# A change to a kernel

A Trainium2 kernel in Tile. Each change is traced through the code before it is run; then its result is given, and at the end why.

## The inputs

From the reference program:

~~~python
D_MODEL = 1024
BATCH = 1
SEQ = 512
DEPTH = 1
SSM_GROUP_CH = 16
SSM_WIDTH = D_MODEL // 2
SSM_GROUPS = SSM_WIDTH // SSM_GROUP_CH
SSM_STATE = 64
DT_MIN = 1e-3
DT_MAX = 1e-1
GMLP_WIDTH = D_MODEL // 2
GMLP_HEADS = 8
GMLP_HEAD_DIM = GMLP_WIDTH // GMLP_HEADS
CHUNK = 128
PROJ_WIDTH = SSM_WIDTH + 2 * GMLP_WIDTH + 2 * D_MODEL
N_EXPERTS = 32
TOP_K = 4
D_EXPERT = D_MODEL
SWIGLU_LIMIT = 7.0
SWIGLU_ALPHA = 1.702
ROUTE_BLOCK = 128
N_MOD = 6
EPS = 1e-6
kernel_name = 'hybrid_s5_gmlp_moe_block'
_first_inputs = setup_inputs
_narrow_inputs = setup_inputs
~~~

The reference program's inputs, by name, type and shape:

~~~text
x: float32 [1, 512, 1024]
c: float32 [1, 1024]
ada_w: float32 [1, 1024, 6144]
ada_b: float32 [1, 6144]
norm1_g: float32 [1, 1024]
w_in: float32 [1, 1024, 3584]
ssm_a_re: float32 [1, 32, 64]
ssm_a_im: float32 [1, 32, 64]
ssm_log_dt: float32 [1, 32]
ssm_b_re: float32 [1, 32, 64, 16]
ssm_b_im: float32 [1, 32, 64, 16]
ssm_c_re: float32 [1, 32, 16, 64]
ssm_c_im: float32 [1, 32, 16, 64]
ssm_d: float32 [1, 512]
ssm_glu_w: float32 [1, 512, 512]
ssm_glu_b: float32 [1, 512]
w_branch_a: float32 [1, 512, 1024]
gmlp_ln_g: float32 [1, 512]
gmlp_ln_b: float32 [1, 512]
gmlp_ws: float32 [1, 8, 128, 128]
gmlp_bs: float32 [1, 8, 128]
w_branch_b: float32 [1, 512, 1024]
w_out: float32 [1, 1024, 1024]
norm2_g: float32 [1, 1024]
router_w: float32 [1, 1024, 32]
router_b: float32 [1, 32]
moe_w_in: float32 [1, 32, 1024, 2048]
moe_b_in: float32 [1, 32, 2048]
moe_w_out: float32 [1, 32, 1024, 1024]
moe_b_out: float32 [1, 32, 1024]
final_g: float32 [1024]
~~~

## The kernel

This version passes the check below. Parts that the changes do not touch are left out, as marked.

~~~python
import math
from contextlib import ExitStack, nullcontext
import concourse.bass as bass
import concourse.tile as tile
from concourse import mybir
from concourse.bass import ds
from concourse._compat import with_exitstack
F32 = mybir.dt.float32
F32R = mybir.dt.float32r
BF16 = mybir.dt.bfloat16
I32 = mybir.dt.int32
U32 = mybir.dt.uint32
AF = mybir.ActivationFunctionType
OP = mybir.AluOpType
MAGIC = 12582912.0
TWO_PI_A = 6.28125
TWO_PI_B = 0.0019350051879882812
TWO_PI_C = 2.0 * math.pi - TWO_PI_A - TWO_PI_B
INV_TWO_PI = 1.0 / (2.0 * math.pi)
LN2_A = 0.693359375
LN2_B = math.log(2.0) - LN2_A
EPS = 1e-6
RSQRT_MAGIC = 1597463007.0
S, D = 512, 1024
NE, TOPK, DE = 32, 4, 1024
SLOT = 32
NBMAX = S // SLOT
LIMIT, ALPHA = 7.0, 1.702
def dap(src, offset, dims):
    return bass.AP(tensor=src.tensor, offset=src.offset + offset, ap=dims)
@with_exitstack
def tile_hybrid_block(ctx: ExitStack, tc: tile.TileContext, x, c, ada_w, ada_b, norm1_g, w_in,
# ... lines 33 to 37 left out
    v, sc, pe, gp = nc.vector, nc.scalar, nc.tensor, nc.gpsimd
    PS = bass.MemoryType.PSUM
    const = ctx.enter_context(tc.tile_pool(name="const", bufs=1))
    big = ctx.enter_context(tc.tile_pool(name="big", bufs=nh))
    dram = ctx.enter_context(tc.tile_pool(name="dram", bufs=1, space=bass.MemoryType.DRAM))
    front = ExitStack()
    sm = front.enter_context(tc.tile_pool(name="sm", bufs=1))
    sst = ExitStack()
    ssm = sst.enter_context(tc.tile_pool(name="ssm", bufs=1, side="right"))
    wst = ExitStack()
    wsp = wst.enter_context(tc.tile_pool(name="wsp", bufs=3))
    psg = front.enter_context(tc.tile_pool(name="psg", bufs=4, space=PS))
    psm = front.enter_context(tc.tile_pool(name="psm", bufs=4, space=PS))
    def H(shape, dt=F32, name="h"):
        return big.tile(shape, dt, tag="H", name=name)
    def G():
        return psg.tile([128, 512], F32, tag="g", name="g")
    def M():
        return psm.tile([128, 512], F32, tag="m", name="m")
    def dump(name, ap):
        if dbg is not None and name in dbg:
            gp.dma_start(dbg[name], ap)
    jp = sm.tile([128, 128], I32, name="jp")
    gp.iota(jp, pattern=[[1, 128]], base=0, channel_multiplier=-1)
    ident = const.tile([128, 128], F32, name="ident")
    v.tensor_scalar(ident, jp, 0.0, None, op0=OP.is_equal)
    halfpi = const.tile([128, 1], F32, name="halfpi")
    v.memset(halfpi, math.pi / 2)
    iota_c = sm.tile([128, 128], F32, name="iota_c")
    gp.iota(iota_c, pattern=[[1, 128]], base=0, channel_multiplier=0,
            allow_small_or_imprecise_dtypes=True)
    cR = sm.tile([8, 128], F32, name="cR")
    nc.sync.dma_start(cR, dap(c, 0, [[128, 8], [1, 128]]))
    def quarter_rows(src, offset, eng):
        t = wsp.tile([128, 256], F32, tag="rb", bufs=3, name="rb")
        for q in range(4):
            eng.dma_start(t[32 * q:32 * q + 32, :], dap(src, offset + 256 * q, [[0, 32], [1, 256]]))
        return t
# ... lines 76 to 78 left out
    def ada_load(vec):
        t = []
        for kk in range(4):
            w = H([128, 2, 1024], name="adaw")
            nc.sync.dma_start(w, dap(ada_w, 2 * kk * 128 * 6144 + vec * 1024,
                                     [[6144, 128], [128 * 6144, 2], [1, 1024]]))
            t.append(w)
        return t
# ... lines 87 to 102 left out
    def wload(src, width, k0, nk, col):
        w = H([128, nk, 512], name="wraw")
        nc.sync.dma_start(w, dap(src, k0 * 128 * width + col,
                                 [[width, 128], [128 * width, nk], [1, 512]]))
        return w
    def wloads(src, width, K, col):
        return [wload(src, width, k0, 4, col) for k0 in range(0, K, 4)]
    raw_in = [wloads(w_in, 3584, 8, 512 * g) for g in range(3)]
    rt = ssm.tile([128, 128], F32, name="rt")
    v.memset(rt, 0.0)
    sml = ssm.tile([128, 34], F32, name="sml")
# ... lines 114 to 123 left out
    def rsqrt_of(dst, ms, pool, n):
        t = pool.tile([128, n], F32, tag="rs_t", bufs=2, name="rs_t")
        u = pool.tile([128, n], F32, tag="rs_u", bufs=2, name="rs_u")
        v.tensor_scalar(t, ms, EPS, None, op0=OP.add)
        v.tensor_scalar(dst.bitcast(I32), t.bitcast(I32), -0.5, RSQRT_MAGIC, op0=OP.mult, op1=OP.add)
        for _ in range(3):
            v.tensor_mul(u, dst, dst)
            v.tensor_mul(u, u, t)
            v.tensor_scalar(u, u, -0.5, 1.5, op0=OP.mult, op1=OP.add)
            v.tensor_mul(dst, dst, u)
    ssq8, ssq = sm.tile([128, 2, 4], F32, name="ssq8"), sm.tile([128, 4], F32, name="ssq")
# ... lines 135 to 139 left out
    rstd1 = sm.tile([128, 4], F32, name="rstd1")
# ... lines 141 to 144 left out
    def split(dst_hi, dst_lo, src, lo=v):
        sc.activation(dst_hi, src, AF.Copy)
        lo.tensor_sub(dst_lo, src, dst_hi)
    def tt(shape, name):
        return ssm.tile([128] + list(shape), F32, name=name)
# ... lines 150 to 154 left out
    keep = sm.tile([128, 12], F32, name="keep")
# ... lines 156 to 172 left out
    ki = ssm.tile([128, 16], I32, name="ki")
# ... lines 174 to 179 left out
    def reduce_angle(dst, src, kt):
        v.tensor_scalar(kt, src, INV_TWO_PI, MAGIC, op0=OP.mult, op1=OP.add)
        v.tensor_scalar(kt, kt, MAGIC, None, op0=OP.subtract)
        v.scalar_tensor_tensor(dst, kt, -TWO_PI_A, src, op0=OP.mult, op1=OP.add)
        v.scalar_tensor_tensor(dst, kt, -TWO_PI_B, dst, op0=OP.mult, op1=OP.add)
        v.scalar_tensor_tensor(dst, kt, -TWO_PI_C, dst, op0=OP.mult, op1=OP.add)
        v.tensor_scalar(dst, dst, -math.pi, math.pi, op0=OP.max, op1=OP.min)
# ... lines 187 to 200 left out
    sc.activation(sh, r1, AF.Sin, scale=0.5)
    sc.activation(t2, r1, AF.Abs)
    sc.activation(cs, t2, AF.Sin, scale=-1.0, bias=halfpi)
    LB = tt([2, 4, 16], "LB")
    LC = tt([2, 4, 16], "LC")
# ... lines 206 to 209 left out
    def cmul(dr, di, ar, ai, br, bi, p, q):
        v.tensor_mul(p, ar, br)
        v.tensor_mul(q, ai, bi)
        v.tensor_sub(dr, p, q)
        v.tensor_mul(p, ar, bi)
        v.tensor_mul(q, ai, br)
        v.tensor_add(di, p, q)
# ... lines 217 to 239 left out
    CB = tt([2, 4, 16], "CB")
# ... lines 241 to 256 left out
    cT = sm.tile([128, 8], F32, name="cT")
    sc.activation(cT, cps[:, 0:8], AF.Silu)
    cTr = sm.tile([128, 8, 32], F32, name="cTr")
    v.tensor_copy(cTr, cT.unsqueeze(2).to_broadcast([128, 8, 32]))
    def ada_vec(vec, w):
        ps = M()
        for k in range(8):
            for q in range(4):
                pe.matmul(ps[32 * q:32 * q + 32, 0:256], cTr[:, k, :],
                          w[k // 2][:, k % 2, 256 * q:256 * q + 256], start=(k == 0), stop=(k == 7))
        return ps
    def to_cols(row, name):
        ps = M()
        for j in range(2):
            pe.transpose(ps[:, 128 * j:128 * j + 128], row[:, 128 * j:128 * j + 128], ident)
        col = sm.tile([128, 8], F32, name=name)
        v.tensor_copy(col.rearrange("p (q j) -> p q j", j=2),
                      ps[:, 0:256].rearrange("p (j q r) -> p q j r", j=2, q=4)[:, :, :, 0])
        return col
    with tc.high_priority():
        rv = wsp.tile([128, 512], F32, tag="t2", bufs=2, name="rv")[:, 0:256]
        ps = ada_vec(1, ada1)
        v.scalar_tensor_tensor(rv, ps[:, 0:256], 1.0, r_b1, op0=OP.add, op1=OP.add)
        rv1 = wsp.tile([128, 512], F32, tag="t2", bufs=2, name="rv")[:, 0:256]
        v.tensor_mul(rv1, rv, r_g1)
        a1 = to_cols(rv1, "a1")
        rv = wsp.tile([128, 512], F32, tag="t2", bufs=2, name="rv")[:, 0:256]
        ps = ada_vec(0, ada0)
# ... lines 285 to 288 left out
        for k in range(8):
# ... lines 290 to 293 left out
            h32 = wsp.tile([128, 512], F32, tag="t2", bufs=2, name="h32")
# ... lines 295 to 299 left out
    def product_steps(acts, channel_major, evac, raws, lo=v, stagger=0):
        K2 = len(acts) // 2
        ps = [G() for _ in range(4)]
        ws = []
        def step(kp, m):
            whi, wlo = ws[kp]
            ms = slice(128 * m, 128 * m + 128)
            for kk in range(2):
                k = 2 * kp + kk
                ahi, alo = acts[k]
                if channel_major:
                    trips = [(whi[:, kk, ms], ahi), (whi[:, kk, ms], alo), (wlo[:, kk, ms], ahi)]
                else:
                    trips = [(ahi[:, ms], whi[:, kk, :]), (ahi[:, ms], wlo[:, kk, :]),
                             (alo[:, ms], whi[:, kk, :])]
                for n, (l, r) in enumerate(trips):
                    pe.matmul(ps[m], l, r, start=(k == 0 and n == 0), stop=(k == 2 * K2 - 1 and n == 2))
        for kp in range(K2):
            raw = raws[kp // 2][:, 2 * (kp % 2):2 * (kp % 2) + 2, :]
            whi = wsp.tile([128, 2, 512], F32R, tag="whi", name="whi")
            wlo = wsp.tile([128, 2, 512], F32R, tag="wlo", name="wlo")
            split(whi, wlo, raw, lo)
            ws.append((whi, wlo))
            if kp < K2 - stagger:
                for m in range(4):
                    step(kp, m)
                    if kp == K2 - 1:
                        evac(m, ps[m])
                    elif stagger:
                        yield kp, m
                if not stagger:
                    yield kp, 3
        for m in range(4 if stagger else 0):
            for kp in range(K2 - stagger, K2):
                step(kp, m)
                if kp == K2 - 1:
                    evac(m, ps[m])
                yield kp, m
    def product(src, width, col, acts, channel_major, evac, raws=None, lo=v):
        for _ in product_steps(acts, channel_major, evac, raws or wloads(src, width, len(acts), col), lo):
            pass
    us = dram.tile([512, 4, 128], F32, name="us")
    zs = dram.tile([512, 4, 128], F32, name="zs")
    def evac_u(m, ps):
        t = wsp.tile([128, 4, 128], F32, tag="t2", bufs=2, name="uT")
        sc.activation(t, ps.rearrange("p (c t) -> p t c", t=4), AF.Copy)
        gp.dma_start(us[128 * m:128 * m + 128], t)
    product(w_in, 3584, 0, hT, True, evac_u, raws=raw_in[0])
    for a in range(2):
        ps = M()
# ... lines 350 to 353 left out
        for h in range(2):
            sc.activation(csel[64 * h:64 * h + 64, a], pv[64 * h:64 * h + 64, :, h, :], AF.Copy)
    def expand(dre, dim, coef, xre, xim, tmp, k0, neg):
        def cc(i):
            return coef[:, i, :, k0:k0 + 4].rearrange("p t k -> p k t").unsqueeze(3).to_broadcast([128, 4, 4, 16])
        def xx(a_):
            return a_[:, k0:k0 + 4].unsqueeze(2).to_broadcast([128, 4, 4, 16])
        re, im, p, q = [tmp[:, n].rearrange("p (k t h) -> p k t h", k=4, t=4) for n in range(4)]
        v.tensor_mul(p, cc(0), xx(xre))
        gp.tensor_mul(q, cc(1), xx(xim))
        v.tensor_sub(re, p, q)
        v.tensor_mul(p, cc(0), xx(xim))
        gp.tensor_mul(q, cc(1), xx(xre))
        if neg:
            v.scalar_tensor_tensor(im, p, -1.0, q, op0=OP.mult, op1=OP.subtract)
        else:
            v.tensor_add(im, p, q)
        for d, s_ in ((dre, re), (dim, im)):
            gp.memset(d, 0.0)
            for g in range(2):
                dv = d.rearrange("p k (t g h) -> p k t g h", t=4, g=2)
                sc.activation(dv[64 * g:64 * g + 64, :, :, g, :], s_[64 * g:64 * g + 64], AF.Copy)
    v.tensor_scalar(cneg, csel[:, 1], -1.0, None, op0=OP.mult)
    kps = psm.tile([128, 512], F32, tag="m", name="kps")
    BT = [H([128, 16, 128], name="BT") for _ in range(2)]
    for qd in range(4):
# ... lines 380 to 383 left out
        for j in range(4):
            pr = 4 * qd + j
            pe.matmul(kps[:, 16 * pr:16 * pr + 16], Be[0][:, j], csel[:, 0, pr], start=True, stop=False)
            pe.matmul(kps[:, 16 * pr:16 * pr + 16], Be[1][:, j], cneg[:, pr], start=False, stop=True)
        for a_ in range(2):
            ps = M()
            for j in range(4):
                pe.transpose(ps[:, 128 * j:128 * j + 128], Be[a_][:, j], ident)
            sc.activation(BT[a_][:, 4 * qd:4 * qd + 4].rearrange("p a b -> p (a b)"), ps, AF.Copy)
    pidx = ssm.tile([128, 4], F32, name="pidx")
    pi = sm.tile([128, 2], I32, name="pi")
# ... lines 395 to 399 left out
    for g in range(2):
        v.tensor_scalar(km[:, :, g], kps[:, 0:256].rearrange("p (k h) -> p k h", h=16),
                        pidx[:, g:g + 1], None, op0=OP.mult)
    v.tensor_mul(kd[96:128], ident[96:128, 96:128].unsqueeze(1).to_broadcast([32, 16, 32]),
                 d_c[96:128].unsqueeze(2).to_broadcast([32, 16, 32]))
    kmv = km.rearrange("p k g h -> p k (g h)")
    v.tensor_add(kmv[96:128], kmv[96:128], kd[96:128])
    IM = H([128, 16, 4, 32], name="IM")
# ... lines 408 to 410 left out
    CC = [H([128, 16, 128], name="CC") for _ in range(2)]
    for qd in range(4):
        ex = H([128, 2, 4, 256], name="ex")
        qs = slice(4 * qd, 4 * qd + 4)
        expand(CC[0][:, qs], CC[1][:, qs], LC, csel[:, 0], csel[:, 1], ex[:, 1], 4 * qd, True)
    ct, st = H([128, 16, 128], name="ct"), H([128, 16, 128], name="st")
    icb = iota_c.unsqueeze(1).to_broadcast([128, 16, 128])
    gp.tensor_mul(ct, ph.unsqueeze(2).to_broadcast([128, 16, 128]), icb)
    v.tensor_scalar(ct, ct, MAGIC, MAGIC, op0=OP.add, op1=OP.subtract)
    for pr in range(16):
        v.scalar_tensor_tensor(st[:, pr], iota_c, phh[:, pr:pr + 1], ct[:, pr], op0=OP.mult, op1=OP.subtract)
        v.scalar_tensor_tensor(st[:, pr], iota_c, phl[:, pr:pr + 1], st[:, pr], op0=OP.mult, op1=OP.add)
    v.tensor_scalar(st, st, -0.5, 0.5, op0=OP.max, op1=OP.min)
    sc.activation(ct, st, AF.Abs)
    sc.activation(ct, ct, AF.Sin, scale=-6.2831845, bias=halfpi)
    sc.activation(st, st, AF.Sin, scale=6.2831845)
    dump("IM", IM)
    dump("BT0", BT[0])
# ... lines 429 to 435 left out
    U = H([128, 16, 128], name="U")
# ... lines 437 to 440 left out
    for qd in range(4):
# ... lines 442 to 456 left out
        for a in range(2):
            for j in range(4):
                js = slice(128 * j, 128 * j + 128)
                v.tensor_tensor_scan(wk[:, 2 + a, js], e4[:, k0 + j:k0 + j + 1].to_broadcast([128, 128]),
                                     wk[:, a, js], 0.0, op0=OP.mult, op1=OP.add)
        ss = wsp.tile([128, 2, 4, 129], F32, tag="ss", bufs=1, name="ss")
        v.memset(ss[:, :, :, 0:1], 0.0)
# ... lines 464 to 473 left out
        ps = M()
# ... lines 475 to 493 left out
    sig = {}
    def gate(g, half, lo):
        sig[g, half] = t = H([128, 4, 512], name="sig")
        product(w_in, 3584, 1536 + 1024 * g + 512 * half, hT, True,
                lambda m, ps, t=t: sc.activation(t[:, m], ps, AF.Sigmoid), lo=lo)
    rows4 = dram.tile([4, 1024], F32, name="rows4")
    def ada_row(vec, r, col=None):
        rb_ = quarter_rows(ada_b, 1024 * vec, gp)
        ps = ada_vec(vec, ada_load(vec))
        rv = wsp.tile([128, 512], F32, tag="t2", bufs=2, name="rv")[:, 0:256]
        if vec == 4:
            g2_ = quarter_rows(norm2_g, 0, gp)
            v.scalar_tensor_tensor(rv, ps[:, 0:256], 1.0, rb_, op0=OP.add, op1=OP.add)
            v.tensor_mul(rv, rv, g2_)
        else:
            v.tensor_add(rv, ps[:, 0:256], rb_)
        gp.dma_start(dap(rows4, 1024 * r, [[256, 4], [1, 256]]), rv[0:128:32, :])
        return to_cols(rv, col) if col else None
    gate(0, 0, gp)
    gate(0, 1, gp)
# ... lines 514 to 518 left out
    for hh in range(2):
        ps = M()
        for j in range(4):
            pe.transpose(ps[:, 128 * j:128 * j + 128], wsr[:, 0, 4 * hh + j], ident)
        sc.activation(wsr[:, 1, 4 * hh:4 * hh + 4].rearrange("p a b -> p (a b)"), ps, AF.Copy)
    lnr = H([128, 2, 512], name="lnr")
    gp.dma_start(lnr[:, 0], dap(gmlp_ln_g, 0, [[0, 128], [1, 512]]))
    gp.dma_start(lnr[:, 1], dap(gmlp_ln_b, 0, [[0, 128], [1, 512]]))
    bst, mv = sm.tile([128, 4, 6], F32, name="bst"), sm.tile([128, 4, 2], F32, name="mv")
# ... lines 528 to 530 left out
    rstdv = sm.tile([128, 4], F32, name="rstdv")
    rsqrt_of(rstdv, mv[:, :, 1], sm, 4)
    for i in range(4):
        v.tensor_scalar(gv[:, i], gv[:, i], mv[:, i, 0:1], rstdv[:, i:i + 1], op0=OP.subtract, op1=OP.mult)
        v.tensor_mul(gv[:, i], gv[:, i], lnr[:, 0])
        v.tensor_add(gv[:, i], gv[:, i], lnr[:, 1])
    for hh in range(4):
        ps = M()
        for j in range(2):
            hd = 2 * hh + j
            hs = slice(64 * hd, 64 * hd + 64)
            o = ps[:, 256 * j:256 * j + 256].rearrange("p (n c) -> p n c", n=4)
            pe.matmul(o, wsr[:, 1, hd], gv[:, :, hs], start=True, stop=True)
            v.scalar_tensor_tensor(gu[:, :, hs], o, bs_c[:, hd:hd + 1], gu[:, :, hs], op0=OP.add, op1=OP.mult)
    umhi, umlo = H([128, 4, 512], F32R, name="umhi"), H([128, 4, 512], F32R, name="umlo")
    for k in range(4):
        ps = M()
# ... lines 548 to 557 left out
    raw_b.append(wloads(w_branch_b, 1024, 4, 512))
    for half in range(2):
        t = sig[1, half]
        product(w_branch_b, 1024, 512 * half, umT, True,
                lambda m, ps, t=t: v.tensor_mul(t[:, m], ps, t[:, m]), raws=raw_b[half])
    sst.close()
    mc = ctx.enter_context(tc.tile_pool(name="mc", bufs=1, side="right", reuse_waits="tile"))
# ... lines 565 to 572 left out
    bhl = H([128, 2, 768], F32R, name="bhl")
    sc.activation(bhl, braw, AF.Copy)
    v.tensor_sub(bhl[64:128], braw[64:128], bhl[64:128].bitcast(F32))
    qsel = mc.tile([128, 3, 128], F32, bufs=1, name="qsel")
    esel = mc.tile([128, 16], F32, bufs=1, name="esel")
# ... lines 578 to 596 left out
    def evac_glu(m, ps):
        t = wsp.tile([128, 512], F32, tag="t2", bufs=2, name="gs")
        sc.activation(t, ps, AF.Sigmoid, bias=glu_bc[:, m:m + 1])
        v.tensor_mul(zt[:, m], t, zt[:, m])
        split(ahi[:, m], alo[:, m], zt[:, m])
    ada_row(5, 3)
    raw_a = [wloads(w_branch_a, 1024, 4, 512 * half) for half in range(2)]
    raw_o = [wloads(w_out, 1024, 8, 512 * half) for half in range(2)]
    g1 = H([128, 1024], name="g1")
    gp.dma_start(g1, dap(rows4, 0, [[0, 128], [1, 1024]]))
    for half in range(2):
        for t in raw_o[half]:
            gp.tensor_mul(t, t, g1[:, 512 * half:512 * half + 512].unsqueeze(1).to_broadcast([128, 4, 512]))
    product(ssm_glu_w, 512, 0, [(zhi[:, k], zlo[:, k]) for k in range(4)], True, evac_glu, raws=raw_g)
    mhi = [H([128, 4, 512], F32R, name="mhi") for _ in range(2)]
    mlo = [H([128, 4, 512], F32R, name="mlo") for _ in range(2)]
    aT = [(ahi[:, k], alo[:, k]) for k in range(4)]
    for half in range(2):
        def evac_a(m, ps, half=half):
            t = sig[0, half][:, m]
            tv = t.rearrange("p (c t) -> p c t", t=4)
            v.tensor_mul(tv, ps.rearrange("p (t c) -> p c t", t=4), tv)
            mm = wsp.tile([128, 512], F32, tag="t2", bufs=2, name="mm")
            v.tensor_add(mm, t, sig[1, half][:, m])
            split(mhi[half][:, m], mlo[half][:, m], mm)
            if half == 0 and m == 0:
                dump("m0", mm)
        product(w_branch_a, 1024, 512 * half, aT, True, evac_a, raws=raw_a[half])
    mT = [(mhi[k // 4][:, k % 4], mlo[k // 4][:, k % 4]) for k in range(8)]
    W = {}
    def weight_loads():
        for e in range(n_exp):
            W[e] = ([], [])
            for k in range(8):
                t = H([128, 2, 1024], name="wi")
                nc.sync.dma_start(t, dap(moe_w_in, (e * 1024 + 128 * k) * 2048, [[2048, 128], [1, 2048]]))
                W[e][0].append(t)
                yield
            for k in range(4):
                t = H([128, 2, 1024], name="wo")
                nc.sync.dma_start(t, dap(moe_w_out, (e * 1024 + 256 * k) * 1024,
                                         [[1024, 128], [128 * 1024, 2], [1, 1024]]))
                W[e][1].append(t)
                yield
    loads, loaded = weight_loads(), [0]
    def prefetch(upto_):
        while loaded[0] < upto_ and next(loads, 1) is None:
            loaded[0] += 1
    bc = H([128, 2, 1024], name="bc")
    for r in range(2):
        gp.dma_start(bc[:, r], dap(rows4, 1024 * (r + 1), [[0, 128], [1, 1024]]))
    g2row, sh2row = bc[:, 0], bc[:, 1]
    x2 = []
    for i in range(2):
        t = H([128, 2, 1024], name="x2")
        gp.dma_start(t, dap(x, i * 256 * 1024, [[1024, 128], [128 * 1024, 2], [1, 1024]]))
        x2.append(t)
    gate2q = mc.tile([128, 256], F32, bufs=1, name="gate2q")
    gate2h = mc.tile([128, 512], F32, bufs=1, name="gate2h")
# ... lines 656 to 659 left out
    acc = dram.tile([S + 64, 1024], F32, name="acc")
    hrow = dram.tile([S, 1024], F32, name="hrow")
    acc4, acc2 = acc.rearrange("t (q d) -> (t q) d", q=4), acc.rearrange("t (q d) -> (t q) d", q=2)
    hrow4, hrow2 = hrow.rearrange("t (q d) -> (t q) d", q=4), hrow.rearrange("t (q d) -> (t q) d", q=2)
    rx, oh = H([128, 2048], name="rx"), H([128, 16, 128], name="oh")
    rv = rx[:, 0:1024].rearrange("p (a n e) -> p a n e", n=2, e=32)
    rep32 = [rx[:, 1024 + 128 * j:1152 + 128 * j] for j in range(4)]
    rw = rx[:, 1536:1792].rearrange("p (k e) -> p k e", k=8)
    iota_r, zrow = rx[:, 1792:1920], oh.rearrange("p a b -> p (a b)")[:, 0:512]
    gp.memset(zrow, 0.0)
    gp.dma_start(dap(acc, S * 1024, [[512, 128], [1, 512]]), zrow)
    gp.dma_start(rw, dap(router_w, 0, [[32, 128], [128 * 32, 8], [1, 32]]))
    rb = oh.rearrange("p a b -> p (a b)")[0:1, 640:672]
    gp.dma_start(rb, dap(router_b, 0, [[0, 1], [1, 32]]))
    one_row = oh.rearrange("p a b -> p (a b)")[0:1, 512:640]
    v.memset(one_row, 1.0)
    cps = M()
# ... lines 677 to 682 left out
    v.tensor_copy(lbias, cps[:, 0:32])
    v.tensor_mul(rw, rw, g2c.unsqueeze(2).to_broadcast([128, 8, 32]))
    tri = sm.tile([128, 128], BF16, name="tri")
    v.tensor_scalar(tri, jp, 0.0, None, op0=OP.is_gt)
    ones = sm.tile([128, 128], BF16, name="ones")
    v.memset(ones, 1.0)
    pidf = sm.tile([128, 3], F32, name="pidf")
    pii = sm.tile([128, 2], I32, name="pii")
    v.tensor_scalar(pii[:, 0:1], pi[:, 0:1], 5, None, op0=OP.arith_shift_right)
    v.tensor_scalar(pii[:, 1:2], pi[:, 0:1], 6, None, op0=OP.arith_shift_right)
    v.tensor_copy(pidf[:, 0:1], pi[:, 0:1])
    v.tensor_copy(pidf[:, 1:3], pii)
    ptok, pq, pj2 = [pidf[:, n:n + 1] for n in range(3)]
    offs = mc.tile([128, 4], F32, name="offs")
    v.tensor_scalar(offs[:, 0:1], pq, -4.0, None, op0=OP.add)
    v.tensor_sub(offs[:, 1:2], ptok, pq)
    v.tensor_scalar(offs[:, 1:2], offs[:, 1:2], float(4 * S + 4), None, op0=OP.add)
    v.tensor_scalar(offs[:, 2:3], pj2, -2.0, None, op0=OP.add)
    v.tensor_sub(offs[:, 3:4], ptok, pj2)
    v.tensor_scalar(offs[:, 3:4], offs[:, 3:4], float(2 * S + 2), None, op0=OP.add)
    rep64 = sm.tile([128, 128], F32, name="rep64")
    gp.iota(iota_r, pattern=[[0, 2], [1, 64]], base=0, channel_multiplier=0,
            allow_small_or_imprecise_dtypes=True)
    v.tensor_scalar(rep64, iota_r, ptok, None, op0=OP.is_equal)
    gp.iota(iota_r, pattern=[[0, 4], [1, 32]], base=0, channel_multiplier=0,
            allow_small_or_imprecise_dtypes=True)
    for j in range(4):
        v.tensor_scalar(rep32[j], iota_r, 32.0 * j, ptok, op0=OP.add, op1=OP.is_equal)
    tok4 = sm.tile([128, 4], F32, name="tok4")
    for i in range(4):
        v.tensor_scalar(tok4[:, i:i + 1], ptok, float(128 * i + 1), None, op0=OP.add)
    h2s = [H([128, 2, 1024], name="h2") for _ in range(2)]
    hx = wsp.tile([128, 2, 4, 129], F32, tag="ss", bufs=1, name="hx").rearrange("p a b c -> p (a b c)")
    ssq2, rstd2 = sm.tile([128, 2, 4], F32, name="ssq2"), sm.tile([128, 4], F32, name="rstd2")
    lg = sm.tile([128, 4, 32], F32, name="lg")
    m8, i8 = sm.tile([128, 4, 8], F32, name="m8"), sm.tile([128, 4, 8], U32, name="i8")
    idf, wts, wsum = [sm.tile([128, 4, n], F32, name=m) for n, m in ((4, "idf"), (4, "wts"), (1, "wsum"))]
    msk = sm.tile([128, 4, 32], BF16, name="msk")
    pos = mc.tile([128, 16], F32, name="pos")
    i32 = iota_c[:, 0:32].unsqueeze(1).to_broadcast([128, 4, 32])
    sc.activation(wsum[:, 0], iota_c[:, 0:1], AF.Exp)
    iota_l = mc.tile([128, 128], F32, name="iota_l")
    gp.tensor_copy(iota_l, iota_c)
    def transposes(i, j):
        xx = x2[i // 2][:, i % 2, 512 * j:512 * j + 512]
        ps = M()
        for k in range(4):
            pe.transpose(ps[:, 128 * k:128 * k + 128], xx[:, 128 * k:128 * k + 128], ident)
        xT = wsp.tile([128, 512], F32, tag="t2", bufs=2, name="xT")
        sc.activation(xT, ps, AF.Copy)
        sc.activation(hx[:, 0:512], xx, AF.Square, scale=1.0 / 32.0, accum_out=ssq2[:, j, i:i + 1])
        return xT
    def logits(i, j, xT):
        ps = M()
        for k in range(4):
            pe.matmul(ps[:, 0:32], xT[:, 128 * k:128 * k + 128], rw[:, 4 * j + k], start=(k == 0), stop=(k == 3))
        if j == 0:
            sc.activation(lg[:, i], ps[:, 0:32], AF.Copy)
        else:
            choose(i, ps[:, 0:32])
    def add_x(half):
        def f(m, ps):
            xx = x2[m // 2][:, m % 2]
            hs = slice(512 * half, 512 * half + 512)
            v.tensor_add(xx[:, hs], ps, xx[:, hs])
            if half:
                prefetch(pf[m])
                gp.dma_start(acc[128 * m:128 * m + 128], xx)
        return f
    mks = [None] * 4
    def choose(i, lps):
        xx, y = x2[i // 2][:, i % 2], rstd2[:, i:i + 1]
        t, u = [sm.tile([128, 1], F32, tag=n, bufs=2, name=n) for n in ("rs1", "rs2")]
        v.tensor_scalar(t, ssq2[:, 0, i:i + 1], ssq2[:, 1, i:i + 1], EPS, op0=OP.add, op1=OP.add)
        v.tensor_scalar(y.bitcast(I32), t.bitcast(I32), -0.5, RSQRT_MAGIC, op0=OP.mult, op1=OP.add)
        v.tensor_scalar(t, t, -0.5, None, op0=OP.mult)
        for _ in range(3):
            v.tensor_scalar(u, y, y, t, op0=OP.mult, op1=OP.mult)
            v.scalar_tensor_tensor(y, u, 1.5, y, op0=OP.add, op1=OP.mult)
        v.tensor_add(lg[:, i], lps, lg[:, i])
        v.scalar_tensor_tensor(lg[:, i], lg[:, i], y, lbias, op0=OP.mult, op1=OP.add)
        v.max(m8[:, i], lg[:, i])
        v.max_index(i8[:, i], m8[:, i], lg[:, i])
        v.tensor_copy(idf[:, i], i8[:, i, 0:4])
        mk = mks[i] = hx[:, 512 + 128 * i:640 + 128 * i].rearrange("p (a b) -> p a b", a=4)
        v.tensor_tensor(mk, idf[:, i].unsqueeze(2).to_broadcast([128, 4, 32]), i32, op=OP.is_equal)
        with nc.allow_low_precision("sums of four zeros or ones"):
            v.reduce_sum(msk[:, i], mk.rearrange("p k e -> p e k"), axis=mybir.AxisListType.X)
        h2 = h2s[i // 2][:, i % 2]
        if i < 3:
            sc.activation(h2, xx, AF.Copy, scale=y)
            gp.tensor_mul(h2, h2, g2row)
            gp.tensor_add(h2, h2, sh2row)
            gp.dma_start(hrow[128 * i:128 * i + 128], h2)
    def positions(i):
        mk, ns = mks[i], slice(4 * i, 4 * i + 4)
        pps = M()
        pe.matmul(pps[:, 0:32], tri, msk[:, i], start=True, stop=(i == 0))
        for j in range(i):
            pe.matmul(pps[:, 0:32], ones, msk[:, j], start=False, stop=(j == i - 1))
        pr = rv[:, ns, 0]
        v.tensor_mul(pr, mk, pps[:, 0:32].unsqueeze(1).to_broadcast([128, 4, 32]))
        v.reduce_sum(pos[:, ns], pr, axis=mybir.AxisListType.X)
        v.tensor_sub(wts[:, i], m8[:, i, 0:4], m8[:, i, 0:1].to_broadcast([128, 4]))
        sc.activation(wts[:, i], wts[:, i], AF.Exp)
        v.reduce_sum(wsum[:, i], wts[:, i], axis=mybir.AxisListType.X)
        v.reciprocal(wsum[:, i], wsum[:, i])
        v.tensor_scalar(wts[:, i], wts[:, i], wsum[:, i], None, op0=OP.mult)
        v.tensor_scalar(rv[:, ns, 0], mk, tok4[:, i:i + 1], None, op0=OP.mult)
        v.tensor_mul(rv[:, ns, 1], mk, wts[:, i].unsqueeze(2).to_broadcast([128, 4, 32]))
        one_hots(0, i)
        if i == 3:
            xx, y, h2 = x2[1][:, 1], rstd2[:, 3:4], h2s[1][:, 1]
            for j in range(2):
                js = slice(512 * j, 512 * j + 512)
                v.scalar_tensor_tensor(h2[:, js], xx[:, js], y, g2row[:, js], op0=OP.mult, op1=OP.mult)
                v.tensor_add(h2[:, js], h2[:, js], sh2row[:, js])
            gp.dma_start(hrow[128 * i:128 * i + 128], h2)
    def one_hots(ch, i):
        for n in range(4 * i, 4 * i + 4):
            v.tensor_scalar(oh[:, n], iota_l, float(128 * ch), pos[:, n:n + 1], op0=OP.add, op1=OP.is_equal)
    product(None, 0, 0, mT, False, add_x(0), raws=raw_o[0])
    with tc.manual_schedule(engines={mybir.EngineType.PE}):
        xT = {}
        for kp, m in product_steps(mT, False, add_x(1), raw_o[1], stagger=3):
            if kp == 0:
                xT[m, 0] = transposes(m, 0)
                if m:
                    logits(m - 1, 0, xT[m - 1, 0])
            elif kp == 1 and m == 0:
                logits(3, 0, xT[3, 0])
            elif kp == 1 and m == 3:
                positions(0)
            elif kp == 2 and m:
                xT[m - 1, 1] = transposes(m - 1, 1)
            elif kp == 3 and m:
                logits(m - 1, 1, xT[m - 1, 1])
        positions(1)
        xT[3, 1] = transposes(3, 1)
        logits(3, 1, xT[3, 1])
        positions(2)
        positions(3)
    wst.close()
    rt = ctx.enter_context(tc.tile_pool(name="rt", bufs=1, side="right", reuse_waits="tile"))
    tab0 = rt.tile([128, 32, 3, 3], I32, name="tab0")
    tab4 = rt.tile([128, 32, 1, 3], I32, name="tab4")
    tabl = dram.tile([NBMAX, 128, 96], I32, name="tabl")
    nbt = rt.tile([1, 33], I32, name="nbt")
    nbf = sm.tile([1, 33], F32, name="nbf")
    cps = M()
    for j in range(4):
        pe.matmul(cps[:, 0:32], ones, msk[:, j], start=(j == 0), stop=(j == 3))
    v.tensor_scalar(nbf[:, 0:32], cps[0:1, 0:32], 1.0 / SLOT, (SLOT - 1) / (2.0 * SLOT), op0=OP.mult, op1=OP.add)
    v.tensor_scalar(nbf[:, 0:32], nbf[:, 0:32], MAGIC, MAGIC, op0=OP.add, op1=OP.subtract)
    v.reduce_max(nbf[:, 32:33], nbf[:, 0:32], axis=mybir.AxisListType.X)
    v.tensor_copy(nbt, nbf)
    def slots(ch, ps_, tile_):
        t = ps_()
        for i in range(4):
            if ch:
                one_hots(ch, i)
            for n in range(4 * i, 4 * i + 4):
                pe.matmul(t[:, 0:64], oh[:, n], rv[:, n].rearrange("p a e -> p (a e)"), start=(n == 0), stop=(n == 15))
        r = tile_("slt")
        sc.activation(r, t[:, 0:64], AF.Copy)
        return r
    def front_tile(n):
        return sm.tile([128, 64], F32, name=n) if n == "slt" else sm.tile([128, 128], F32, name=n)
    def tables(r, reps, tab, halves, ps_, tile_):
        N = len(reps)
        ps = ps_()
        for n, rep in enumerate(reps):
            pe.matmul(ps[:, 64 * n:64 * n + 64], rep, r, start=True, stop=True)
        pv = ps[:, 0:64 * N].rearrange("p (n v e) -> p n v e", n=N, v=2)
        iv, em = [tile_(n).rearrange("p (n e) -> p n e", e=32)[:, 0:N] for n in ("iv", "em")]
        tv = tab.rearrange("p e n w -> p n e w")
        parts = ([(slice(0, 1), 2.0, 2)] if halves else []) + [(slice(int(halves), N), 4.0, 0)]
        v.tensor_scalar(em, pv[:, :, 0], 0.0, None, op0=OP.is_equal)
        for sl, mul, o in parts:
            v.tensor_scalar(iv[:, sl], pv[:, sl, 0], mul, offs[:, o:o + 1], op0=OP.mult, op1=OP.add)
        v.scalar_tensor_tensor(tv[:, :, :, 0], em, 8192.0, iv, op0=OP.mult, op1=OP.add)
        for sl, mul, o in parts:
            v.scalar_tensor_tensor(tv[:, sl, :, 1], em[:, sl], offs[:, o + 1:o + 2], iv[:, sl], op0=OP.mult, op1=OP.add)
        sc.activation(tv[:, :, :, 2].bitcast(F32), pv[:, :, 1], AF.Copy)
    xab = [rt.tile([128, 512], F32, name=f"xab{a}") for a in range(3)]
    xcd = [[rt.tile([128, 256], F32, name=f"xcd{a}{b}") for b in range(3)] for a in range(3)]
# ... lines 869 to 875 left out
    mo = ctx.enter_context(tc.tile_pool(name="mo", bufs=2, reuse_waits="tile"))
    pab = ctx.enter_context(tc.tile_pool(name="pab", bufs=1, space=PS, reuse_waits="tile"))
    pcd = ctx.enter_context(tc.tile_pool(name="pcd", bufs=3, space=PS, reuse_waits="tile"))
    pst = ctx.enter_context(tc.tile_pool(name="pst", bufs=2, space=PS, reuse_waits="tile"))
    def mo_tile(n):
        if n == "slt":
            return mo.tile([128, 512], F32, tag="xab", bufs=2, name=n)[:, 0:64]
        return mo.tile([128, 256], F32, tag={"iv": "g", "em": "u"}[n], bufs=1, name=n)[:, 0:128]
    def PT():
        return pst.tile([128, 512], F32, tag="pt", name="pt")
    def gather(dst, rows_, idx, n):
        gp.indirect_dma_start(out=dst, out_offset=None, in_=rows_,
                              in_offset=bass.IndirectOffsetOnAxis(ap=idx, axis=0),
                              bounds_check=n * S - 1, oob_is_err=False)
    nbs = {}
    def gather_all(e, b=0, end=3):
        if b == 0:
            nbs[e] = nc.values_load(nbt[0:1, e:e + 1], min_val=0, max_val=NBMAX)
            gather(xab[e % 3], hrow2, tab0[:, e, 0, 0:1], 2)
        else:
            gather(xcd[e % 3][b - 1], hrow4, rows_of(e)[b - 1][:, 0:1], 4)
        if b < end:
            with tc.If(nbs[e] > b + 2):
                gather_all(e, b + 1, end)
    def rows_of(e):
        return [tab0[:, e, 1], tab0[:, e, 2], tab4[:, e, 0]]
    def transposed(src, n, tag, bufs):
        ps = PT()
        for j in range(n):
            pe.transpose(ps[:, 128 * j:128 * j + 128], src[:, 128 * j:128 * j + 128], ident)
        t = mo.tile([128, 128 * n], F32, tag=tag, bufs=bufs, name=tag)
        sc.activation(t, ps[:, 0:128 * n], AF.Copy)
        return t.rearrange("p (a b) -> p a b", a=n)
    def swiglu(p, act_tag, act_bufs):
        g, u, sg = [mo.tile([128, 256], F32, tag=t, bufs=1, name=t) for t in ("g", "u", "s")]
        act = mo.tile([128, 256], F32, tag=act_tag, bufs=act_bufs, name="act")
        v.tensor_scalar(g, p[:, 0:256], LIMIT, None, op0=OP.min)
        sc.activation(sg, g, AF.Sigmoid, scale=ALPHA)
        v.tensor_scalar(u, p[:, 256:512], -LIMIT, LIMIT, op0=OP.max, op1=OP.min)
        v.tensor_mul(g, g, sg)
        v.scalar_tensor_tensor(act, u, 1.0, g, op0=OP.add, op1=OP.mult)
        return act
    def biased(o, s_, n, cols_, first=True):
        return pe.matmul(o, s_, bhl[:, n, cols_], start=first, stop=False)
    def ab_up(xT, wi, sel, n):
        p = [pab.tile([128, 512], F32, tag=f"pu{u}", name="pu") for u in range(2)]
        for u in range(2):
            biased(p[u], sel[:, 1 + u], n, slice(0, 512))
        for k, u in [(k, u) for k in range(4) for u in range(2)] + [(k, u) for u in range(2) for k in range(4, 8)]:
            for g in range(2):
                pe.matmul(p[u][64 * g:64 * g + 64, :].rearrange("p (a b) -> p a b", a=2),
                          xT[:, k % 4, 64 * (k // 4):64 * (k // 4) + 64],
                          wi[k][:, :, 512 * g + 256 * u:512 * g + 256 * u + 256], start=False, stop=(k == 7))
        return p
    def ab_down(p, aT, j, wo, ks):
        for k in ks:
            for g in range(2):
                pe.matmul(p[64 * g:64 * g + 64, :], aT[:, k % 2, 16 * (k - k % 4):16 * (k - k % 4) + 64],
                          wo[k // 2 + j][:, k % 2, 512 * g:512 * g + 512], start=False, stop=(j == 1 and k == 5))
    def PC():
        return pcd.tile([128, 512], F32, tag="pc", name="pc")
    def c_up(xT, wi, sel, n, out=("actc", 3)):
        p = PC()
        biased(p, sel[:, 0], n, slice(0, 512))
        for k in range(8):
            for g in range(4):
                pe.matmul(p[32 * g:32 * g + 32, :].rearrange("p (a b) -> p a b", a=2),
                          xT[:, k % 2, 32 * (k // 2):32 * (k // 2) + 32], wi[k][:, :, 256 * g:256 * g + 256],
                          start=False, stop=(k == 7))
        return swiglu(p, *out)
    def c_down(aT, wo, sel, n, row):
        p = PC()
        biased(p[:, 0:256], sel[:, 0], n, slice(512, 768))
        for k in range(8):
            for g in range(4):
                pe.matmul(p[32 * g:32 * g + 32, 0:256], aT[:, k % 2, 32 * (k // 2):32 * (k // 2) + 32],
                          wo[k // 2][:, k % 2, 256 * g:256 * g + 256], start=False, stop=(k == 7))
        y = mo.tile([128, 256], F32, tag="yc", bufs=2, name="yc")
        v.scalar_tensor_tensor(y, p[:, 0:256], row[:, 2:3].bitcast(F32), gate2q, op0=OP.mult, op1=OP.mult)
        give(y, acc4, row[:, 1:2])
    def give(y, rows_, icol):
        gp.indirect_dma_start(out=rows_, out_offset=bass.IndirectOffsetOnAxis(ap=icol, axis=0),
                              in_=y, in_offset=None, compute_op=OP.add)
    def late_cols(e, ib):
        t = mo.tile([128, 3], I32, tag="lc", bufs=1, name="lc")
        gp.dma_start(t, tabl[ds(ib, 1), :, 3 * e:3 * e + 3].rearrange("o p w -> (o p) w"))
        return t
    late = dram.tile([NBMAX, 128, 256], F32, name="late")
    def of(ib):
        return late[ds(ib, 1)].rearrange("o p d -> (o p) d")
    gather_all(0, end=2)
    def later_tables(ch):
        t = mo.tile([128, 512], F32, tag="yab", bufs=1, name="tl").bitcast(I32)[:, 0:384]
        tn = t.rearrange("p (n e w) -> p e n w", n=4, w=3)
        tables(slots(ch, PT, mo_tile), rep32, tn, False, PT, mo_tile)
        if ch == 1:
            v.tensor_copy(tab4, tn[:, :, 0:1])
        gp.dma_start(tabl[4 * ch:4 * ch + 4].rearrange("n p f -> p n f"), t.rearrange("p (n f) -> p n f", n=4))
    later_tables(1)
    with tc.If(nc.values_load(nbt[0:1, 32:33], min_val=0, max_val=NBMAX) > 8):
        for ch in (2, 3):
            later_tables(ch)
    with tc.If(nbs[0] > 4):
        gather_all(0, 3)
    gather_all(1)
    prefetch(24)
    def expert(e, xT, sel):
# ... lines 983 to 987 left out
        def x_of(b):
            return transposed(x_[b], 2, "xc", 2)
        def up(b):
            act[b] = c_up(x_of(b), wi, sel, n)
        def down(b):
            c_down(transposed(act[b], 2, "ac", 2), wo, sel, n, rows_[b])
        def up_late():
            with tc.For_i(5, nb, 1) as ib:
                gather(x_[2], hrow4, late_cols(e, ib)[:, 0:1], 4)
                gp.dma_start(of(ib), c_up(x_of(2), wi, sel, n, ("yc", 2)))
        def down_late():
            with tc.For_i(5, nb, 1) as ib:
                al = mo.tile([128, 256], F32, tag="yc", bufs=2, name="al")
                gp.dma_start(al, of(ib))
                c_down(transposed(al, 2, "ac", 2), wo, sel, n, late_cols(e, ib))
        def more(f, late_f, b=0):
            with tc.If(nb > b + 2):
                if b < 3:
                    f(b)
                    more(f, late_f, b + 1)
                else:
                    late_f()
        more(up, up_late)
        p = ab_up(xT, wi, sel, n)
        ab = [swiglu(t, "act", 2) for t in p]
        nxt = start(e + 1) if e + 1 < n_exp else None
        aT0 = transposed(ab[0], 2, "aab", 2)
        more(down, down_late)
        pd = pab.tile([128, 512], F32, tag="pd", name="pd")
        for u in range(2):
            biased(pd[:, 256 * u:256 * u + 256], sel[:, 1 + u], n, slice(512, 768), u == 0)
        ab_down(pd, aT0, 0, wo, (0, 1))
        aT1 = transposed(ab[1], 2, "aab", 2)
        ab_down(pd, aT0, 0, wo, (4, 5))
        ab_down(pd, aT1, 1, wo, (0, 1, 4, 5))
        yo = mo.tile([128, 512], F32, tag="yab", bufs=1, name="yab")
# ... lines 1024 to 1028 left out
    def start(e):
        xT = transposed(xab[e % 3], 4, "xab", 2)
        sel = mo.tile([128, 3, 128], F32R, tag="sel", bufs=2, name="sel")
        v.tensor_scalar(sel, qsel, esel[:, e % 16:e % 16 + 1], None, op0=OP.mult)
        return xT, sel
    with tc.manual_schedule(engines={mybir.EngineType.PE}):
        s_ = start(0)
        for e in range(n_exp):
            s_ = expert(e, *s_)
    fg = H([128, 1024], name="fg")
    nc.sync.dma_start(fg, dap(final_g, 0, [[0, 128], [1, 1024]]))
    fs, fr = mo.tile([128, 4], F32, bufs=1, name="fs"), mo.tile([128, 4], F32, bufs=1, name="fr")
    for i in range(4):
        t = H([128, 2, 1024], name="fin")
        nc.sync.dma_start(t[:, 0], acc[128 * i:128 * i + 128])
        sc.activation(t[:, 1], t[:, 0], AF.Square, scale=1.0 / 32.0, accum_out=fs[:, i:i + 1])
        rsqrt_of(fr[:, i:i + 1], fs[:, i:i + 1], mo, 1)
        v.scalar_tensor_tensor(t[:, 1], t[:, 0], fr[:, i:i + 1], fg, op0=OP.mult, op1=OP.mult)
        nc.sync.dma_start(dap(out, i * 128 * 1024, [[1024, 128], [1, 1024]]), t[:, 1])
_INS = ['x', 'c', 'ada_w', 'ada_b', 'norm1_g', 'w_in', 'ssm_a_re', 'ssm_a_im', 'ssm_log_dt',
        'ssm_b_re', 'ssm_b_im', 'ssm_c_re', 'ssm_c_im', 'ssm_d', 'ssm_glu_w', 'ssm_glu_b',
# ... lines 1050 to 1052 left out
def kernel(**inputs):
# ... lines 1054 to 1058 left out
    for name in _INS:
        a = np.ascontiguousarray(inputs[name])
        arrays[f"in_{name}"] = a
        args.append(nc.dram_tensor(f"in_{name}", a.shape, mybir.dt.from_np(a.dtype),
                                   kind="ExternalInput").ap())
    args.append(nc.dram_tensor("out", (1, S, D), F32, kind="ExternalOutput").ap())
    with tile.TileContext(nc) as tc:
        tile_hybrid_block(tc, *args)
    r = run_bass_kernel_spmd(nc, [arrays], core_ids=[0])
    return r.results[0]["out"]
~~~

## The check

Each version is built for the chip and then run in the instruction-level simulator with its race detector on. The run must end, and the outputs must be finite and agree with the reference within bounds. A version can fail by a data race, a semaphore race, a deadlock, NaN or inf, wrong values, a read of memory that it has not written, or a refusal by the build. The simulator fills memory that was never written with NaN and refuses most reads of bytes that still belong to an earlier tile. Tile gives a tile its slot at its first write; tiles of one tag take their slots in the order in which the code first writes them, while other ready work may be reordered; a deadlock over slots is found when the kernel is built. The race detector takes semaphore waits and drains, with what follows from them, as order. Queue order serves between TensorE's matmuls and transposes, except in the row-tile case below; on another engine it does not order a compute instruction's write after an earlier compute instruction's read, whatever the distance. It also counts as data races, when nothing orders them, two engines on one PSUM bank and 32-partition quadrant, reads included; two matmuls from different row tiles of one tiling mode into one bank and quadrant; and two Pool instructions in which different Q7 cores both read or both write the same 16 partitions, the cores being counted from each operand's start partition. A wait on an engine's compute instruction covers its earlier compute instructions. Most reads of SBUF or PSUM bytes last written under another tensor's name are refused, padding included.

## Change 1, to the kernel above

~~~diff
--- before.py
+++ after.py
@@ -708,6 +708,8 @@
             allow_small_or_imprecise_dtypes=True)
     for j in range(4):
         v.tensor_scalar(rep32[j], iota_r, 32.0 * j, ptok, op0=OP.add, op1=OP.is_equal)
+    one_col = sm.tile([128, 1], F32, name="one_col")
+    v.memset(one_col, 1.0)
     tok4 = sm.tile([128, 4], F32, name="tok4")
     for i in range(4):
         v.tensor_scalar(tok4[:, i:i + 1], ptok, float(128 * i + 1), None, op0=OP.add)
@@ -738,20 +740,18 @@
             pe.matmul(ps[:, 0:32], xT[:, 128 * k:128 * k + 128], rw[:, 4 * j + k], start=(k == 0), stop=(k == 3))
         if j == 0:
             sc.activation(lg[:, i], ps[:, 0:32], AF.Copy)
-        else:
-            choose(i, ps[:, 0:32])
+        return ps[:, 0:32]
     def add_x(half):
         def f(m, ps):
             xx = x2[m // 2][:, m % 2]
             hs = slice(512 * half, 512 * half + 512)
             v.tensor_add(xx[:, hs], ps, xx[:, hs])
             if half:
+                nc.sync.dma_start(acc[128 * m:128 * m + 128], xx)
                 prefetch(pf[m])
-                gp.dma_start(acc[128 * m:128 * m + 128], xx)
         return f
-    mks = [None] * 4
-    def choose(i, lps):
-        xx, y = x2[i // 2][:, i % 2], rstd2[:, i:i + 1]
+    def norm(i):
+        y = rstd2[:, i:i + 1]
         t, u = [sm.tile([128, 1], F32, tag=n, bufs=2, name=n) for n in ("rs1", "rs2")]
         v.tensor_scalar(t, ssq2[:, 0, i:i + 1], ssq2[:, 1, i:i + 1], EPS, op0=OP.add, op1=OP.add)
         v.tensor_scalar(y.bitcast(I32), t.bitcast(I32), -0.5, RSQRT_MAGIC, op0=OP.mult, op1=OP.add)
@@ -759,51 +759,58 @@
         for _ in range(3):
             v.tensor_scalar(u, y, y, t, op0=OP.mult, op1=OP.mult)
             v.scalar_tensor_tensor(y, u, 1.5, y, op0=OP.add, op1=OP.mult)
+    mks = [hx[:, 512 + 128 * i:640 + 128 * i].rearrange("p (a b) -> p a b", a=4) for i in range(4)]
+    def choose(i, lps):
+        y, mk, ns = rstd2[:, i:i + 1], mks[i], slice(4 * i, 4 * i + 4)
         v.tensor_add(lg[:, i], lps, lg[:, i])
         v.scalar_tensor_tensor(lg[:, i], lg[:, i], y, lbias, op0=OP.mult, op1=OP.add)
         v.max(m8[:, i], lg[:, i])
         v.max_index(i8[:, i], m8[:, i], lg[:, i])
         v.tensor_copy(idf[:, i], i8[:, i, 0:4])
-        mk = mks[i] = hx[:, 512 + 128 * i:640 + 128 * i].rearrange("p (a b) -> p a b", a=4)
         v.tensor_tensor(mk, idf[:, i].unsqueeze(2).to_broadcast([128, 4, 32]), i32, op=OP.is_equal)
         with nc.allow_low_precision("sums of four zeros or ones"):
             v.reduce_sum(msk[:, i], mk.rearrange("p k e -> p e k"), axis=mybir.AxisListType.X)
-        h2 = h2s[i // 2][:, i % 2]
+        v.tensor_sub(wts[:, i], m8[:, i, 0:4], m8[:, i, 0:1].to_broadcast([128, 4]))
+        sc.activation(wts[:, i], wts[:, i], AF.Exp, accum_out=wsum[:, i])
+        sc.activation(rv[:, ns, 0], mk, AF.Copy, scale=tok4[:, i:i + 1])
+    def rows(i):
+        xx, y, h2 = x2[i // 2][:, i % 2], rstd2[:, i:i + 1], h2s[i // 2][:, i % 2]
         if i < 3:
             sc.activation(h2, xx, AF.Copy, scale=y)
             gp.tensor_mul(h2, h2, g2row)
             gp.tensor_add(h2, h2, sh2row)
-            gp.dma_start(hrow[128 * i:128 * i + 128], h2)
+        else:
+            for j in range(2):
+                js = slice(512 * j, 512 * j + 512)
+                v.scalar_tensor_tensor(h2[:, js], xx[:, js], y, g2row[:, js], op0=OP.mult, op1=OP.mult)
+                v.tensor_add(h2[:, js], h2[:, js], sh2row[:, js])
+        gp.dma_start(hrow[128 * i:128 * i + 128], h2)
     def positions(i):
         mk, ns = mks[i], slice(4 * i, 4 * i + 4)
         pps = M()
         pe.matmul(pps[:, 0:32], tri, msk[:, i], start=True, stop=(i == 0))
         for j in range(i):
             pe.matmul(pps[:, 0:32], ones, msk[:, j], start=False, stop=(j == i - 1))
-        pr = rv[:, ns, 0]
-        v.tensor_mul(pr, mk, pps[:, 0:32].unsqueeze(1).to_broadcast([128, 4, 32]))
-        v.reduce_sum(pos[:, ns], pr, axis=mybir.AxisListType.X)
-        v.tensor_sub(wts[:, i], m8[:, i, 0:4], m8[:, i, 0:1].to_broadcast([128, 4]))
-        sc.activation(wts[:, i], wts[:, i], AF.Exp)
-        v.reduce_sum(wsum[:, i], wts[:, i], axis=mybir.AxisListType.X)
+        v.tensor_mul(rv[:, ns, 1], mk, pps[:, 0:32].unsqueeze(1).to_broadcast([128, 4, 32]))
+        v.reduce_sum(pos[:, ns], rv[:, ns, 1], axis=mybir.AxisListType.X)
+        if i < 3:
+            for n in range(4 * i, 4 * i + 4):
+                sc.activation(oh[:, n], iota_l, AF.Abs, bias=pos[:, n:n + 1], scale=-1.0)
+                sc.activation(oh[:, n], oh[:, n], AF.Relu, bias=one_col, scale=-1.0)
         v.reciprocal(wsum[:, i], wsum[:, i])
         v.tensor_scalar(wts[:, i], wts[:, i], wsum[:, i], None, op0=OP.mult)
-        v.tensor_scalar(rv[:, ns, 0], mk, tok4[:, i:i + 1], None, op0=OP.mult)
         v.tensor_mul(rv[:, ns, 1], mk, wts[:, i].unsqueeze(2).to_broadcast([128, 4, 32]))
-        one_hots(0, i)
         if i == 3:
-            xx, y, h2 = x2[1][:, 1], rstd2[:, 3:4], h2s[1][:, 1]
-            for j in range(2):
-                js = slice(512 * j, 512 * j + 512)
-                v.scalar_tensor_tensor(h2[:, js], xx[:, js], y, g2row[:, js], op0=OP.mult, op1=OP.mult)
-                v.tensor_add(h2[:, js], h2[:, js], sh2row[:, js])
-            gp.dma_start(hrow[128 * i:128 * i + 128], h2)
+            one_hots(0, i)
     def one_hots(ch, i):
         for n in range(4 * i, 4 * i + 4):
             v.tensor_scalar(oh[:, n], iota_l, float(128 * ch), pos[:, n:n + 1], op0=OP.add, op1=OP.is_equal)
+    def spread(t, i):
+        for n in range(4 * i, 4 * i + 4):
+            pe.matmul(t[:, 0:64], oh[:, n], rv[:, n].rearrange("p a e -> p (a e)"), start=(n == 0), stop=(n == 15))
     product(None, 0, 0, mT, False, add_x(0), raws=raw_o[0])
-    with tc.manual_schedule(engines={mybir.EngineType.PE}):
-        xT = {}
+    with tc.manual_schedule(engines={mybir.EngineType.PE, mybir.EngineType.DVE}):
+        xT, lps = {}, {}
         for kp, m in product_steps(mT, False, add_x(1), raw_o[1], stagger=3):
             if kp == 0:
                 xT[m, 0] = transposes(m, 0)
@@ -812,16 +819,29 @@
             elif kp == 1 and m == 0:
                 logits(3, 0, xT[3, 0])
             elif kp == 1 and m == 3:
+                norm(2)
                 positions(0)
             elif kp == 2 and m:
                 xT[m - 1, 1] = transposes(m - 1, 1)
             elif kp == 3 and m:
-                logits(m - 1, 1, xT[m - 1, 1])
+                lps = logits(m - 1, 1, xT[m - 1, 1])
+                if m < 3:
+                    norm(m - 1)
+                choose(m - 1, lps)
+                rows(m - 1)
         positions(1)
         xT[3, 1] = transposes(3, 1)
-        logits(3, 1, xT[3, 1])
+        slot_ps = psg.tile([128, 512], F32, tag="g", name="slot_ps")
+        spread(slot_ps, 0)
+        lps = logits(3, 1, xT[3, 1])
+        norm(3)
+        choose(3, lps)
+        spread(slot_ps, 1)
         positions(2)
+        spread(slot_ps, 2)
         positions(3)
+        rows(3)
+        spread(slot_ps, 3)
     wst.close()
     rt = ctx.enter_context(tc.tile_pool(name="rt", bufs=1, side="right", reuse_waits="tile"))
     tab0 = rt.tile([128, 32, 3, 3], I32, name="tab0")
@@ -837,12 +857,10 @@
     v.reduce_max(nbf[:, 32:33], nbf[:, 0:32], axis=mybir.AxisListType.X)
     v.tensor_copy(nbt, nbf)
     def slots(ch, ps_, tile_):
-        t = ps_()
-        for i in range(4):
-            if ch:
-                one_hots(ch, i)
-            for n in range(4 * i, 4 * i + 4):
-                pe.matmul(t[:, 0:64], oh[:, n], rv[:, n].rearrange("p a e -> p (a e)"), start=(n == 0), stop=(n == 15))
+        t = ps_() if ch else slot_ps
+        for i in range(4 if ch else 0):
+            one_hots(ch, i)
+            spread(t, i)
         r = tile_("slt")
         sc.activation(r, t[:, 0:64], AF.Copy)
         return r
~~~

### Trace

1. The hunks in order.
   - New `one_col` [128,1] in `sm`, memset to 1.0.
   - `logits` returns its PSUM slice and no longer calls `choose`.
   - `add_x`: the `acc` store moves to the sync queue, ahead of `prefetch`.
   - `choose` is split. `norm(i)` reads `ssq2[:, 0/1, i]` and writes `rstd2[:, i]`. `choose` also fills `wts`, `wsum` (by `accum_out`) and `rv[:, ns, 0]`. `rows(i)` writes `h2s` and `hrow`.
   - `positions`: its scratch moves to `rv[:, ns, 1]`, and for i < 3 the one-hots come from ScalarE (Abs, then Relu).
   - `spread` is new. `slot_ps` takes a slot of tag "g", and DVE joins the manual schedule.
   - The driver loop places `norm`, `choose`, `rows` and `spread`. `slots(0)` uses `slot_ps`.

2. `one_col` is 4 bytes per partition and is memset before any use. As an ACTIVATE bias it is a [128,1] SBUF operand, which the Trainium skill's ScalarE page allows. It closes.

3. `add_x`: the DMA reads `xx` after the DVE add of half 1 wrote it. Tile tracks the tile `x2` and the DRAM tile `acc`, whichever queue issues the DMA. The move adds no unordered access.

4. Order of the driver. `product_steps(mT, ..., stagger=3)` has `K2 = 8 // 2 = 4`. For kp = 0 it satisfies `kp < K2 - stagger` (0 < 1) and yields (0,0), (0,1), (0,2), (0,3). For kp = 1..3 only the splits are written. The second loop then runs m outside and kp inside: (1,0), (2,0), (3,0), (1,1), (2,1), (3,1), (1,2), (2,2), (3,2), (1,3), (2,3), (3,3). `evac(m)` comes in the kp = 3 step, just before the yield (3,m).

5. Producers of `ssq2`. The only printed writer is in `transposes(i, j)`: `accum_out=ssq2[:, j, i:i + 1]`. With j = 0 it runs at (0,0)..(0,3) and covers all four i. With j = 1 it runs under `elif kp == 2 and m`:
   - (2,1) writes `ssq2[:, 1, 0]`.
   - (2,2) writes `ssq2[:, 1, 1]`.
   - (2,3) writes `ssq2[:, 1, 2]`.
   - `transposes(3, 1)` after the loop writes `ssq2[:, 1, 3]`.

6. Consumers of `ssq2`, first trips. At (3,1), m < 3 gives `norm(0)`, after (2,1): written. At (3,2), `norm(1)` follows (2,2): written. After the loop, `norm(3)` follows `transposes(3, 1)`: written.

7. Is `norm(2)` placed after its producer? The branch `elif kp == 1 and m == 3:` runs `norm(2)` and then `positions(0)`, so the call is at (1,3). The producer `transposes(2, 1)` is at (2,3), the next yield. In code order the read `v.tensor_scalar(t, ssq2[:, 0, 2:3], ssq2[:, 1, 2:3], EPS, ...)` therefore precedes the only write of `ssq2[:, 1, 2]`.

8. Might some other line supply that value or repeat `norm(2)`? At (3,3) the guard `if m < 3` is false, so only `choose(2, lps)` and `rows(2)` run. No memset of `ssq2` is printed; the tile is allocated in `sm` just before `lg`, and nothing between allocation and the loop writes plane 1. The part writes of plane 0 give the tile its slot, so Tile itself has no reason to reject the later read.

9. Could scheduling put the write first? DVE is in `manual_schedule`, so its instructions keep code order. Independently of that, Tile records dependencies in the order traced: read first, write second, which is a write-after-read. The ScalarE accumulator write at (2,3) is made to wait for the read, never the reverse. So the read meets unwritten bytes on every schedule, and no race is left over.

10. What follows from it: `t` takes NaN from the fill. `y` is seeded from those bits, and three rounds of `u = y*y*t` make `rstd2[:, 2]` NaN, then `lg[:, 2]` through the scalar `y`, and `h2` for tokens 256..383. The NaN is a consequence of the read in step 7.

11. Slots of `slot_ps`: tag "g" has four buffers and the four `ps` of the product hold them. `slot_ps` is first written by `spread(slot_ps, 0)`, after the loop, when `evac(0)` has read `ps[0]`. All of its producers, and `evac(0)`, precede it in code order, which PE and DVE both keep here, so no cycle arises.

12. PSUM accumulation in `slot_ps`: `start=(n == 0)` is set only on n = 0, and n runs 0..15 over `spread` 0..3. Between them come matmuls into tag "m" tiles, which are in other banks, so the bits of the `slot_ps` bank are not cleared. Sixteen terms accumulate.

13. `spread` reads: for i = 0, `oh[:, 0:4]` and both planes of `rv` come from `choose(0)` and `positions(0)`; for i = 1 from `positions(1)`, called before it; for 2 from the call just above it; for 3 from `choose(3, lps)` and `positions(3)`. Plane 1 of `rv` holds the position product first and the weights last, and the `reduce_sum` sits between those two writes on DVE.

14. One-hots by ScalarE: relu(1 - |pos - iota|) with integers gives 1 at equality and 0 at a distance of 1 or more. `pos` is a [128,1] bias, scale is -1. `wsum` by `accum_out` uses the same kind of output as `ssq2`. Both are legal.

15. `lps` is held in an "m" slot only until `choose`. At (3,m) no further M() intervenes; after the loop only `spread` and `norm(3)` come between. Four buffers suffice.

16. The fault of step 7 is certain on every schedule and comes before anything else found; steps 11 to 15 close. The forecast is that `norm(2)` at (1,3) reads `ssq2[:, 1, 2]`, which `transposes(2, 1)` writes only at (2,3): a read of memory never written, with NaN as its trail.

Verdict before the run: it reads memory that it has not written, or goes out of bounds (chance of passing: 3 in 100).

### Result

The version read memory that it had not written, or went out of bounds.

~~~text
RuntimeError: Attempt to read data for sbuf tensor ssq2_2682 (id: 304) accessed memory that's uninitialized
~~~

## Trying a fix

Step 7 found this fault. The tensor `ssq2_2682` in the message is the tile `ssq2`, and the refused bytes are column 2 of plane 1, read by `norm(2)` at (1,3). A repair must place that call between `transposes(2, 1)` at (2,3) and `choose(2, lps)` at (3,3).

~~~diff
--- before.py
+++ after.py
@@ -820,8 +820,9 @@
                 logits(3, 0, xT[3, 0])
             elif kp == 1 and m == 3:
-                norm(2)
                 positions(0)
             elif kp == 2 and m:
                 xT[m - 1, 1] = transposes(m - 1, 1)
+                if m == 3:
+                    norm(2)
             elif kp == 3 and m:
                 lps = logits(m - 1, 1, xT[m - 1, 1])
~~~

With the call at (2,3), both planes of `ssq2` are written for column 2 before `norm(2)`, and `rstd2[:, 2:3]` is ready for `choose` and `rows`. The other three calls already follow their producers. The move adds no tile, and its wait on ScalarE rests only on the evacuation at (3,2), which is earlier in DVE order. The remaining risk is a second fault that the first hid, in slot order with DVE scheduled by hand, or in the ScalarE one-hots; steps 11 to 15 and a recount find none. Chance of passing: 88 in 100.

The patched version passed the check.

The pass confirms that all four `norm` calls now follow both writers of their columns; the patched version was not run on a chip. It cures the fault, giving up only the place of `norm(2)` ahead of `positions(0)`. "A repair must place that call" is too strong: an earlier `Square` would also serve. "rests only on the evacuation" is false: that `Square` also overwrites `hx[:, 0:512]` after `transposes(1, 1)`.

## Why change 1 failed

Tile orders accesses as the code writes them, so it can keep a later write behind a read but cannot supply the read with a value. That the read is then refused comes from the simulator's treatment of unwritten memory. Before the change the same arithmetic stood in `choose`, called from `logits(2, 1, ...)` at (3,3), behind `transposes(2, 1)`.

A chip would be harmed too, by the code: the same order stands, so `rstd2[:, 2]` would come from whatever those bytes held, spoiling tokens 256 to 383 (not run).

The trace in hindsight. The forecast was right, and by the real cause. Steps 4 to 7 decided it.

Step 15 is false where it says "after the loop only `spread` and `norm(3)` come between". Between `lps = logits(3, 1, xT[3, 1])` and `choose(3, lps)` there is only `norm(3)`; `spread(slot_ps, 0)` stands before the logits and `spread(slot_ps, 1)` after `choose`. Its conclusion on slots is unaffected. Step 13 is false where it draws both planes of `rv` for i = 1 from `positions(1)` and for i = 2 from the call just above: plane 0 comes from `choose(1)` at (3,2) and from `choose(2)` at (3,3). Each still precedes its `spread`, so the conclusion stands. Step 1 is false where it has the driver loop place `spread`: all four of its calls on `slot_ps` come after the loop.

The patched version keeps the lines of steps 11 to 15, so the slot of `slot_ps`, its accumulation and the ScalarE one-hots pass the simulator. The NaN trail of step 10 was not run, since the read was refused first.

To carry over. When a reader of a statistic is placed at a given yield of a staggered generator, list the yields in order and check that every writer of that same index comes before the reader in code order, at an earlier yield or earlier within the same one, as in the patch.
